# A change to a kernel

A Trainium2 kernel in Tile for eight cores. Each change is traced through the code before it is run; then its result is given, and at the end why.

## The inputs

From the reference program:

~~~python
D_MODEL = 1024
BATCH = 1
SEQ = 1024
DEPTH = 1
FOX_HEADS = 8
FOX_HEAD_DIM = 64
FOX_WIDTH = FOX_HEADS * FOX_HEAD_DIM
Q_BLOCK = 128
GLA_HEADS = 4
GLA_KEY_DIM = 64
GLA_VAL_DIM = 128
GLA_K_WIDTH = GLA_HEADS * GLA_KEY_DIM
GLA_V_WIDTH = GLA_HEADS * GLA_VAL_DIM
GLA_GATE_RANK = 16
GLA_TAU = 16.0
GLA_CHUNK = 64
POOL_WINDOWS = (2, 4, 8, 16)
POOL_GROUPS = len(POOL_WINDOWS)
POOL_GROUP_DIM = 128
POOL_WIDTH = POOL_GROUPS * POOL_GROUP_DIM
N_BRANCHES = 3
RMS_EPS = 1e-6
IN_SPLITS = (FOX_WIDTH, FOX_WIDTH, FOX_WIDTH, FOX_HEADS,
             GLA_K_WIDTH, GLA_K_WIDTH, GLA_V_WIDTH, GLA_GATE_RANK,
             POOL_WIDTH,
             FOX_WIDTH, GLA_V_WIDTH, POOL_WIDTH,
             N_BRANCHES * D_MODEL)
IN_WIDTH = sum(IN_SPLITS)
kernel_name = 'hybrid_fox_gla_pool_gated_block'
_drawn_inputs = setup_float32
def setup_float32(seed: int = 0) -> dict:
    key = jax.random.key(0)
    ks = jax.random.split(key, 18)
    f32 = jnp.float32
    def nrm(k, shape, std):
        return jax.random.normal(k, shape, f32) * std
    return {
        'x': nrm(ks[0], (BATCH, SEQ, D_MODEL), 1.0),
        'c': nrm(ks[1], (BATCH, D_MODEL), 1.0),
        'w_ada': nrm(ks[2], (DEPTH, D_MODEL, 3 * D_MODEL), 0.5 * D_MODEL ** -0.5),
        'b_ada': nrm(ks[3], (DEPTH, 3 * D_MODEL), 0.01),
        'g_pre': 1.0 + nrm(ks[4], (DEPTH, D_MODEL), 0.1),
        'g_post': 1.0 + nrm(ks[5], (DEPTH, D_MODEL), 0.1),
        'w_in': nrm(ks[6], (DEPTH, D_MODEL, IN_WIDTH), D_MODEL ** -0.5),
        'b_forget': 2.0 + nrm(ks[7], (DEPTH, FOX_HEADS), 0.5),
        'w_gla_gate': nrm(ks[8], (DEPTH, GLA_GATE_RANK, GLA_K_WIDTH), GLA_GATE_RANK ** -0.5),
        'b_gla_gate': nrm(ks[9], (DEPTH, GLA_K_WIDTH), 0.1),
        'g_gla_norm': 1.0 + nrm(ks[10], (DEPTH, GLA_V_WIDTH), 0.1),
        'w_pool': nrm(ks[11], (DEPTH, POOL_GROUPS, POOL_GROUP_DIM, POOL_GROUP_DIM), POOL_GROUP_DIM ** -0.5),
        'pool_scale': 1.0 + nrm(ks[12], (DEPTH, POOL_WIDTH), 0.1),
        'w_br_fox': nrm(ks[13], (DEPTH, FOX_WIDTH, D_MODEL), FOX_WIDTH ** -0.5),
        'w_br_gla': nrm(ks[14], (DEPTH, GLA_V_WIDTH, D_MODEL), GLA_V_WIDTH ** -0.5),
        'w_br_pool': nrm(ks[15], (DEPTH, POOL_WIDTH, D_MODEL), POOL_WIDTH ** -0.5),
        'w_out': nrm(ks[16], (DEPTH, D_MODEL, D_MODEL), D_MODEL ** -0.5),
    }
def setup_float32(seed=0):
    import zlib
    import numpy as np
    out = dict(_drawn_inputs(seed))
    spreads = {}
    factors = {'b_ada': 4.411, 'b_gla_gate': 5.77, 'g_gla_norm': 2.82, 'pool_scale': 3.156}
    for name, (base, spread) in spreads.items():
        noise = np.random.default_rng([zlib.crc32(name.encode()), seed]).standard_normal(out[name].shape)
        drawn = base * np.exp(spread * noise) if base else spread * noise
        out[name] = jnp.asarray(drawn.astype(out[name].dtype))
    for name, factor in factors.items():
        out[name] = (out[name] * factor).astype(out[name].dtype)
    return out
def setup_inputs():
    return {k: jnp.asarray(v).astype(jnp.bfloat16) for k, v in setup_float32(0).items()}
~~~

## The kernel

This version passes the check below.

~~~python
import numpy as np
import ml_dtypes
from contextlib import ExitStack
import concourse.bass as bass
from concourse import mybir
from concourse.libnrt import get_dma_mask_from_physical
from concourse.replica_groups import PhysicalAddress, logical_to_physical_core_id
BF = mybir.dt.bfloat16
F32 = mybir.dt.float32
ACTF = mybir.ActivationFunctionType
ALU = mybir.AluOpType
AX = mybir.AxisListType
GROUPS = [list(range(8))]
HEAD = ("core_a", "core_b")
ALLAX = ("core_a", "core_b", "hbm")
O_FQ, O_FK, O_FV, O_FF = 0, 512, 1024, 1536
O_GQ, O_GK, O_GV, O_LR = 1544, 1800, 2056, 2568
O_PU = 2584
O_ZF, O_ZG, O_ZP = 3096, 3608, 4120
O_M = 4632
def input_shard_spec():
    return {
        "x": (None, ALLAX, None),
        "w_ada": (None, None, ALLAX),
        "b_ada": (None, ALLAX),
        "b_forget": (None, ALLAX),
        "w_gla_gate": (None, None, HEAD),
        "b_gla_gate": (None, HEAD),
        "g_gla_norm": (None, HEAD),
        "w_pool": (None, HEAD, None, "hbm"),
        "pool_scale": (None, ALLAX),
    }
def _consts():
    idx = np.arange(128)
    ident = np.eye(128, dtype=np.float32)
    mask_s = np.where(idx[None, :] > idx[:, None], -1e30, 0.0)
    mask_t = mask_s.T
    tri = (idx[:, None] <= idx[None, :]).astype(np.float32)
    ones = np.ones((128, 128), np.float32)
    sel = np.zeros((128, 3, 128), np.float32)
    for k, r in enumerate((5, 6, 7)):
        sel[r, k, :] = 1.0
    cb = np.concatenate([ident, mask_s, mask_t, tri, ones, sel.reshape(128, 384)], axis=1)
    cf = np.concatenate([tri, ones, ident[:, :8]], axis=1)
    bands = np.zeros((4, 128, 2, 144), np.float32)
    for g, w in enumerate((2, 4, 8, 16)):
        tp = idx[:, None]
        t = np.arange(144)[None, :]
        win = ((t - w < tp) & (tp <= t)).astype(np.float32)
        eye = (tp == t).astype(np.float32)
        bands[g, :, 0] = win / np.minimum(t + 1, w) - eye
        bands[g, :, 1] = win / w - eye
    b16 = ml_dtypes.bfloat16
    return cb.astype(b16), cf.astype(np.float32), bands.reshape(4 * 128, 288).astype(b16)
def kernel(tc, ins, outs):
    nc = tc.nc
    out = outs[0]
    x, w_in = ins["x"], ins["w_in"]
    cb_np, cf_np, band_np = _consts()
    cb_d = nc.inline_tensor(cb_np, name="cb_const")
    cf_d = nc.inline_tensor(cf_np, name="cf_const")
    band_d = nc.inline_tensor(band_np, name="band_const")
    half_d = nc.inline_tensor(np.repeat(np.arange(2, dtype=np.float32), 64).reshape(128, 1), name="half_const")
    ET = mybir.EngineType
    V, A, G = nc.vector, nc.scalar, nc.gpsimd
    with (
        tc.sbuf_pool(name="const", bufs=1) as cp,
        tc.psum_pool(name="psm", bufs=8) as psm,
        ExitStack() as st,
    ):
        st.enter_context(tc.manual_schedule(engines={ET.Activation, ET.DVE, ET.PE, ET.SP, ET.Pool}))
        def small():
            return psm.tile([128, 512], F32, name="small")
        rows = cp.tile([19, 128], BF, name="rows")
        cols = cp.tile([128, 19], BF, name="cols")
        c_col, gpre, bada = cols[:, 0:8], cols[:, 8:16], cols[:, 16:19]
        cb = cp.tile([128, 8 * 128], BF, name="cb")
        ident = cp.tile([128, 128], BF, name="ident")
        cf = cp.tile([128, 264], F32, name="cf")
        band = cp.tile([128, 2, 144], BF, name="band")
        bfor = cp.tile([128, 1], BF, name="bfor")
        bgla = cp.tile([128, 1], BF, name="bgla")
        ggla = cp.tile([128, 1], BF, name="ggla")
        pscale = cp.tile([64, 1], BF, name="pscale")
        wgate = cp.tile([16, 128], BF, name="wgate")
        wpool = cp.tile([128, 64], BF, name="wpool")
        halfc = cp.tile([64, 1], F32, name="halfc")
        ident = ident[:]
        mask_s = cb[:, 128:256]
        mask_t = cb[:, 256:384]
        tri = cb[:, 384:512]
        ones = cb[:, 512:640]
        wh = cp.tile([128, 8, 512], BF, name="wh")
        wn = cp.tile([128, 8, 273], BF, name="wn")
        wpu = cp.tile([128, 8, 128], BF, name="wpu")
        wpuT = cp.tile([128, 8, 128], BF, name="wpuT")
        hT = cp.tile([128, 8, 1024], BF, name="hT")
        hT_own = cp.tile([128, 8, 128], BF, name="hT_own")
        hT_half = cp.tile([128, 8, 512], BF, name="hT_half")
        nat = cp.tile([128, 8, 192], BF, name="nat")
        gvn = cp.tile([128, 4, 128], BF, name="gvn")
        lrn = cp.tile([128, 4, 16], BF, name="lrn")
        lrT = cp.tile([16, 512], BF, name="lrT")
        wbr = cp.tile([128, 3, 4, 1024], BF, name="wbr")
        oga = [cp.tile([128, 4, 128], BF, name=f"oga{b}") for b in range(3)]
        gall = cp.tile([128, 8, 128], BF, name="gall")
        og_src = cp.tile([128, 8, 128], BF, name="og_src")
        sall = cp.tile([64, 8, 128], F32, name="sall")
        macc = cp.tile([128, 8, 128], BF, name="macc")
        x_own = cp.tile([128, 1024], BF, name="x_own")
        wmp = st.enter_context(tc.sbuf_pool(name="wmp", bufs=3, reuse_waits="tile"))
        wp = st.enter_context(tc.sbuf_pool(name="work", bufs=1, reuse_waits="tile"))
        def f4(name):
            return wp.tile([128, 1024], F32, name=name, tag="f4", bufs=4)
        def tmp(name):
            return wp.tile([128, 1024], BF, name=name, tag="tmp", bufs=3)
        def big16(name):
            return wmp.tile([128, 8, 1024], BF, name=name, tag="big16")
        hr = big16("hr")[:].rearrange("p (a b) c -> p a (b c)", a=4).rearrange("p a (r f) -> p a r f", r=8)
        wada = wp.tile([128, 8, 384], BF, name="wada", tag="ada")
        gpost = wp.tile([128, 1024], BF, name="gpost")
        def wcols(dst, off, n):
            nc.sync.dma_start(
                out=dst,
                in_=w_in[0, :, bass.ds(off, n)].rearrange("(k p) c -> p k c", p=128),
                allow_slow_non_contiguous=True,
            )
        nc.sync.dma_start(out=x_own[:], in_=x[0])
        A.dma_start(out=ident, in_=cb_d[:, 0:128])
        A.preload_act_table_set("natural_log_exp_and_others")
        nc.sync.dma_start(out=rows[0:8, :], in_=ins["c"][0, :].rearrange("(k p) -> k p", p=128))
        nc.sync.dma_start(out=wada[:], in_=ins["w_ada"][0].rearrange("(k p) c -> p k c", p=128))
        A.dma_start(out=rows[8:16, :], in_=ins["g_pre"][0, :].rearrange("(k p) -> k p", p=128))
        A.dma_start(out=rows[16:19, :], in_=ins["b_ada"][0, :].rearrange("(s p) -> s p", p=128))
        eps = cp.tile([128, 1], F32, name="eps")
        wz = cp.tile([128, 512], BF, name="wz")
        modc = cp.tile([128, 8, 3], F32, name="modc")
        G.memset(eps[:], 1e-6)
        V.memset(wz[:], 0.0)
        cc1 = ExitStack()
        cc = cc1.enter_context(tc.collective(replica_groups=GROUPS, shared_outs=[modc[:]] + [hr[:, q] for q in range(4)], sems=5))
        pid = nc.partition_id()
        head = pid // 2
        half = pid % 2
        wcols(wh[:, :, 0:64], O_ZF + pid * 64, 64)
        wcols(wh[:, :, 64:128], O_ZP + pid * 64, 64)
        nc.sync.dma_start(out=wpool[:], in_=ins["w_pool"][0, 0])
        wcols(wpu[:], O_PU + head * 128, 128)
        e_c = cp.tile([128, 8], F32, name="e_c")
        r_c = cp.tile([128, 8], F32, name="r_c")
        sc = cp.tile([128, 8], BF, name="sc")
        mcol = cp.tile([128, 3], F32, name="mcol")
        acol = cp.tile([128, 8], F32, name="acol")
        ssq = cp.tile([128, 2], F32, name="ssq")
        ssq1 = cp.tile([128, 1], F32, name="ssq1")
        rstd = cp.tile([128, 1], F32, name="rstd")
        lnt = cp.tile([128, 1], F32, name="lnt")
        eps4 = cp.tile([128, 1], F32, name="eps4")
        modf = modc[:].rearrange("p r s -> p (r s)")
        def warm(n):
            for k in range(n):
                nc.tensor.matmul(small()[:], wz[:, 0:128], wz[:], start=True, stop=True)
        qa = wp.tile([128, 1024], BF, name="qa")
        ka = wp.tile([128, 1024], BF, name="ka")
        ff = cp.tile([128, 8], F32, name="ff")
        sgn = cp.tile([128, 1], F32, name="sgn")
        zer = cp.tile([128, 8], F32, name="zer")
        lfx = cp.tile([128, 8], F32, name="lfx")
        gsc = cp.tile([128, 1], F32, name="gsc")
        bglaf = cp.tile([128, 1], F32, name="bglaf")
        nbgla = cp.tile([128, 1], F32, name="nbgla")
        bforf = cp.tile([128, 1], F32, name="bforf")
        pscf = cp.tile([64, 1], F32, name="pscf")
        G.memset(qa[64:96, :], 0.0)
        G.memset(qa[64:66, :], 1.0)
        G.memset(ka[64:96, :], 0.0)
        G.memset(ka[96:97, :], 1.0)
        G.memset(nat[:, :, 128:192], 1.0)
        G.memset(sgn[0:64, :], -1.0 / 16)
        G.memset(sgn[64:128, :], 1.0 / 16)
        G.memset(zer[:], 0.0)
        G.memset(lfx[:], 0.0)
        G.memset(eps4[:], 4e-6)
        G.memset(og_src[:], 0.0)
        warm(9)
        junk = f4("junk")
        xn = cp.tile([128, 1024], BF, name="xn")
        xT = [cp.tile([128, 512], BF, name=f"xT{q}") for q in range(2)]
        A.activation(junk[:, 0:512], x_own[:, 0:512], ACTF.Square, accum_out=ssq[:, 0:1])
        V.scalar_tensor_tensor(junk[:, 512:1024], x_own[:, 512:1024], 1.0, x_own[:, 512:1024], ALU.mult, ALU.mult, accum_out=ssq[:, 1:2])
        V.tensor_tensor(ssq1[:], ssq[:, 0:1], ssq[:, 1:2], ALU.add)
        A.activation(lnt[:], ssq1[:], ACTF.Ln, scale=1.0 / 1024, bias=eps[:])
        A.activation(rstd[:], lnt[:], ACTF.Exp, scale=-0.5)
        V.tensor_scalar(xn[:], x_own[:], rstd[:], None, ALU.mult)
        p_t = [psm.tile([128, 4, 128], BF, name="small") for q in range(2)]
        for k in range(8):
            nc.tensor.transpose(p_t[k // 4][:, k % 4, :], xn[:, k * 128:(k + 1) * 128], ident)
        V.tensor_copy(xT[0][:], p_t[0][:].rearrange("p k t -> p (k t)"))
        p_c = psm.tile([128, 19], BF, name="small")
        nc.tensor.transpose(p_c[:], rows[:], ident[0:19, 0:19])
        V.tensor_copy(cols[:], p_c[:])
        A.copy(xT[1][:], p_t[1][:].rearrange("p k t -> p (k t)"))
        A.activation(e_c[:], c_col, ACTF.Exp, scale=-1.0)
        V.tensor_scalar(e_c[:], e_c[:], 1.0, None, ALU.add)
        V.reciprocal(r_c[:], e_c[:])
        V.tensor_tensor(sc[:], r_c[:], c_col, ALU.mult)
        psm_mod = small()
        for s in range(3):
            for k in range(8):
                nc.tensor.matmul(psm_mod[:, s:s + 1], wada[:, k, s * 128:(s + 1) * 128], sc[:, k:k + 1], start=(k == 0), stop=(k == 7))
        V.tensor_tensor(mcol[:], psm_mod[:, 0:3], bada, ALU.add)
        inc = {}
        for q in (None, 0, 1, 2, 3):
            if q is None:
                inc[4] = cc.remote_dma_broadcast_einops(modc[:], mcol[:], remote_sem=cc.sems[4], repeat="R p f -> S p R f")
            else:
                inc[q] = cc.remote_dma_broadcast_einops(hr[:, q], xT[q // 2][:, (q % 2) * 256:(q % 2 + 1) * 256], remote_sem=cc.sems[q], repeat="R p f -> S p R f")
        cc.wait_inc(cc.sems[4], inc[4], acquire=[modc[:]])
        for q in range(4):
            cc.wait_inc(cc.sems[q], inc[q], acquire=[hr[:, q]])
        cc1.close()
        cc2 = ExitStack()
        cc = cc2.enter_context(tc.collective(replica_groups=GROUPS, shared_outs=[sall[:], oga[0][:], oga[1][:], gall[:]], sems=4))
        p_w = [psm.tile([128, 4, 128], BF, name="small") for q in range(2)]
        for k in range(8):
            nc.tensor.transpose(p_w[k // 4][:, k % 4, :], wpu[:, k, :], ident)
        V.tensor_copy(wpuT[:, 0:4, :], p_w[0][:])
        A.copy(wpuT[:, 4:8, :], p_w[1][:])
        warm(2)
        p_wp = small()
        for k in range(8):
            nc.tensor.matmul(p_wp[:, k * 64:(k + 1) * 64], wpuT[:, k, :], wpool[:], start=True, stop=True)
        A.copy(wn[:, :, 0:64], p_wp[:].rearrange("p (k c) -> p k c", k=8))
        wcols(wn[:, :, 64:128], O_FV + pid * 64, 64)
        wcols(wn[:, :, 128:129], O_FF + pid, 1)
        wcols(wh[:, :, 128:192], O_FQ + pid * 64, 64)
        wcols(wh[:, :, 192:256], O_FK + pid * 64, 64)
        nc.sync.dma_start(out=bfor[:], in_=ins["b_forget"][:, :].to_broadcast([128, 1]))
        wcols(wn[:, :, 257:273], O_LR, 16)
        wcols(wn[:, :, 129:257], O_GV + head * 128, 128)
        nc.sync.dma_start(out=wgate[:, 0:64], in_=ins["w_gla_gate"][0])
        nc.sync.dma_start(out=wgate[:, 64:128], in_=ins["w_gla_gate"][0])
        nc.sync.dma_start(out=bgla[0:64, :], in_=ins["b_gla_gate"][0, :].unsqueeze(1))
        nc.sync.dma_start(out=bgla[64:128, :], in_=ins["b_gla_gate"][0, :].unsqueeze(1))
        nc.sync.dma_start(out=cf[:], in_=cf_d[:])
        nc.sync.dma_start(out=cb[:], in_=cb_d[:])
        wcols(wh[:, :, 256:320], O_GQ + head * 64, 64)
        wcols(wh[:, :, 320:384], O_GK + head * 64, 64)
        wcols(wh[:, :, 384:512], O_ZG + head * 128, 128)
        landed = []
        scr = cp.tile([1, 32], BF, name="scr")
        def big_load(dst, src, probe):
            n = len(landed)
            if n >= 3:
                nc.sync.dma_start(out=scr[0:1, n:n + 1], in_=landed[n - 3])
            nc.sync.dma_start(out=dst, in_=src)
            landed.append(probe)
        wms = {}
        def load_wm(b):
            wms[b] = big16("wm")
            c0 = O_M + (2, 0, 1)[b] * 1024
            for k in range(0, 8, 2):
                big_load(wms[b][:, k:k + 2, :], w_in[0, k * 128:(k + 2) * 128, c0:c0 + 1024].rearrange("(k p) c -> p k c", p=128), wms[b][0:1, k, 0:1])
        load_wm(0)
        nc.sync.dma_start(out=band[:], in_=band_d[bass.ds(head * 128, 128), :].rearrange("p (a b) -> p a b", a=2))
        nc.sync.dma_start(out=pscale[:], in_=ins["pool_scale"][0, :].unsqueeze(1))
        nc.sync.dma_start(out=ggla[:], in_=ins["g_gla_norm"][0, :].unsqueeze(1))
        nc.sync.dma_start(out=halfc[:], in_=half_d[bass.ds(half * 64, 64), :])
        load_wm(1)
        load_wm(2)
        for b in range(3):
            w = ins[("w_br_pool", "w_br_fox", "w_br_gla")[b]][0].rearrange("(j p) d -> p j d" if b == 2 else "(p j) d -> p j d", j=4)
            for j in range(0, 4, 2):
                big_load(wbr[:, b, j:j + 2], w[:, j:j + 2], wbr[0:1, b, j, 0:1])
        big_load(gpost[:], ins["g_post"][:, :].to_broadcast([128, 1024]), gpost[0:1, 0:1])
        warm(3)
        V.scalar_tensor_tensor(acol[:], modf[:, 8:16], 1.0, gpre, ALU.add, ALU.mult)
        for k in range(8):
            src = hr[:, k // 2, :, (k % 2) * 128:(k % 2 + 1) * 128]
            dst = hT[:, k, :].rearrange("p (r t) -> p r t", r=8)
            if k in (3, 7):
                A.activation(dst, src, ACTF.Identity, scale=acol[:, k:k + 1], bias=modf[:, k:k + 1])
            else:
                V.tensor_scalar(dst, src, acol[:, k:k + 1], modf[:, k:k + 1], ALU.mult, ALU.add)
        for k in range(8):
            G.tensor_copy(hT_half[:, k, :], hT[:, k, bass.ds(half * 512, 512)])
        V.tensor_copy(hT_own[:], hT[:, :, bass.ds(pid * 128, 128)])
        gcol = cp.tile([128, 8], BF, name="gcol")
        G.tensor_copy(gcol[:], modf[:, 16:24])
        G.tensor_copy(bforf[:], bfor[:])
        G.tensor_copy(bglaf[:], bgla[:])
        G.tensor_scalar(nbgla[:], bgla[:], -1.0, None, ALU.mult)
        G.tensor_copy(pscf[:], pscale[:])
        G.tensor_copy(gsc[:], ggla[:])
        def proj(c0, c1, h, src=None):
            ps = small()
            for k in range(8):
                mv = hT[:, k, h * 512:(h + 1) * 512] if src is None else src[:, k, :]
                nc.tensor.matmul(ps[0:c1 - c0, :], wh[:, k, c0:c1], mv, start=(k == 0), stop=(k == 7))
            return ps
        p_z = [small(), small()]
        for kq in range(4):
            for h in range(2):
                for k in range(2 * kq, 2 * kq + 2):
                    nc.tensor.matmul(p_z[h][:], wh[:, k, 0:128], hT[:, k, h * 512:(h + 1) * 512], start=(k == 0), stop=(k == 7))
        szp = wp.tile([64, 1024], BF, name="szp")[:]
        szf = wp.tile([64, 1024], BF, name="szf")[:]
        A.preload_act_table_set("silu_and_others")
        for h in range(2):
            A.activation(szp[:, h * 512:(h + 1) * 512], p_z[h][64:128, :], ACTF.Silu)
            A.activation(szf[:, h * 512:(h + 1) * 512], p_z[h][0:64, :], ACTF.Silu)
        A.preload_act_table_set("natural_log_exp_and_others")
        def nat_pair(t):
            ps = small()
            for i in range(2):
                for k in range(8):
                    nc.tensor.matmul(ps[:, i * 129:(i + 1) * 129], hT[:, k, (t + i) * 128:(t + i + 1) * 128], wn[:, k, 0:129], start=(k == 0), stop=(k == 7))
            psv = ps[:, 0:258].rearrange("p (i c) -> p i c", i=2)
            V.tensor_copy(ff[:, t:t + 2], psv[:, :, 128])
            A.copy(nat[:, t:t + 2, 0:128], psv[:, :, 0:128])
        def gv_pair(t):
            ps = small()
            for i in range(2):
                for k in range(8):
                    nc.tensor.matmul(ps[:, i * 144:(i + 1) * 144], hT_half[:, k, (t + i) * 128:(t + i + 1) * 128], wn[:, k, 129:273], start=(k == 0), stop=(k == 7))
            psv = ps[:, 0:288].rearrange("p (i c) -> p i c", i=2)
            V.tensor_copy(lrn[:, t:t + 2, :], psv[:, :, 128:144])
            A.copy(gvn[:, t:t + 2, :], psv[:, :, 0:128])
        fill_ps = {}
        tg = wp.tile([128, 3, 8, 128], BF, name="tg", tag="ada")
        def fill_mm(b, q):
            ps = fill_ps[b, q] = small()
            for e in range(4):
                col = (q * 4 + e) * 128
                for k in range(8):
                    nc.tensor.matmul(ps[:, e * 128:(e + 1) * 128], wms[b][:, k, col:col + 128], hT_own[:, k, :], start=(k == 0), stop=(k == 7))
        def fill_out(b, q, eng=None):
            dst, src = tg[:, b, q * 4:(q + 1) * 4, :], fill_ps[b, q][:].rearrange("p (a b) -> p a b", a=4)
            if eng is A:
                A.copy(dst, src)
            else:
                V.tensor_copy(dst, src)
        def fqk(h):
            hs = slice(h * 512, (h + 1) * 512)
            p_fqk = proj(128, 256, h)
            A.mul(qa[0:64, hs], p_fqk[0:64, :], 0.125)
            A.copy(ka[0:64, hs], p_fqk[64:128, :])
        for t in range(0, 8, 2):
            nat_pair(t)
        fa = cp.tile([128, 8], F32, name="fa")
        fm = cp.tile([128, 8], F32, name="fm")
        lf = cp.tile([128, 8], F32, name="lf")
        A.activation(fa[:], ff[:], ACTF.Abs, bias=bforf[:])
        A.activation(fa[:], fa[:], ACTF.Exp, scale=-1.0)
        A.activation(fa[:], fa[:], ACTF.Ln, bias=1.0)
        V.tensor_scalar(fm[:], ff[:], bforf[:], 0.0, ALU.add, ALU.min)
        V.tensor_tensor(lf[:], fm[:], fa[:], ALU.subtract)
        V.tensor_tensor_scan(lfx[:, 1:8], lf[:, 0:7], zer[:, 0:7], 0.0, ALU.add, ALU.add)
        gv_pair(0)
        gv_pair(2)
        p_f = small()
        nc.tensor.matmul(p_f[:, 0:8], cf[:, 0:128], lf[:], start=True, stop=False)
        nc.tensor.matmul(p_f[:, 0:8], cf[:, 128:256], lfx[:], start=False, stop=True)
        hl = cp.tile([128, 8, 2], BF, name="hl")
        V.tensor_scalar(hl[:, :, 0], p_f[:, 0:8], -1.0, None, ALU.mult)
        V.scalar_tensor_tensor(hl[:, :, 1], p_f[:, 0:8], -1.0, hl[:, :, 0], ALU.mult, ALU.subtract)
        p_lr = psm.tile([16, 4, 128], BF, name="small")
        for c in range(4):
            nc.tensor.transpose(p_lr[:, c, :], lrn[:, c, :], ident)
        V.tensor_copy(lrT[:], p_lr[:].rearrange("p c t -> p (c t)"))
        nm = cp.tile([128, 8], BF, name="nm")
        nm2 = cp.tile([128, 4, 2], F32, name="nm2")
        def s_pass(i):
            w = (i + 1) * 128
            for hh, h in enumerate(range(0, w, 512)):
                ps = small()
                e = min(w, h + 512)
                diag = e == w
                nc.tensor.matmul(ps[:, 0:e - h], qa[0:66, i * 128:(i + 1) * 128], ka[0:66, h:e], start=True, stop=not diag, skip_group_check=True)
                if diag:
                    nc.tensor.matmul(ps[:, w - 128 - h:w - h], ident, mask_s, start=False, stop=True, skip_group_check=True)
                dst = nm[:, i:i + 1] if i < 4 else nm2[:, i - 4, hh:hh + 1]
                V.tensor_reduce(dst, ps[:, 0:e - h], AX.X, ALU.max, negate=True)
        def nm_row(h):
            p_nm = small()
            for i in range(4):
                nc.tensor.matmul(p_nm[0:1, i * 128:(i + 1) * 128], nm[:, 4 * h + i:4 * h + i + 1], ident, start=True, stop=True)
            A.copy(qa[96:97, h * 512:(h + 1) * 512], p_nm[0:1, :])
        pT = [wp.tile([128, 1024 - j * 128], BF, name=f"pT{j}") for j in range(8)]
        def st_pass(j, h):
            lo = j * 128
            a, e = max(lo, h * 512), (h + 1) * 512
            ps = small()
            diag = a == lo
            nc.tensor.matmul(ps[:, 0:e - a], ka[0:97, lo:lo + 128], qa[0:97, a:e], start=True, stop=not diag, skip_group_check=True)
            if diag:
                nc.tensor.matmul(ps[:, 0:128], ident, mask_t, start=False, stop=True, skip_group_check=True)
            A.activation(pT[j][:, a - lo:e - lo], ps[:, 0:e - a], ACTF.Exp)
        fqk(0)
        p_gl = small()
        nc.tensor.matmul(p_gl[:], wgate[:], lrT[:], start=True, stop=True)
        ga = f4("ga")[:, 0:512]
        gm = f4("gm")[:, 0:512]
        A.activation(ga, p_gl[:], ACTF.Abs, bias=bglaf[:])
        A.activation(gm, p_gl[:], ACTF.Relu, scale=-1.0, bias=nbgla[:])
        A.activation(ga, ga, ACTF.Exp, scale=-1.0)
        A.activation(ga, ga, ACTF.Ln, bias=1.0)
        cum = f4("cum")[:, 0:512].rearrange("p (a b) -> p a b", a=4)
        V.tensor_tensor_scan(cum.rearrange("p a b -> p (a b)"), gm, ga, 0.0, ALU.add, ALU.add)
        rel = f4("rel")[:, 0:512].rearrange("p (a b) -> p a b", a=4)
        relf = rel.rearrange("p a b -> p (a b)")
        V.tensor_tensor(rel, cum, cum[:, :, 63:64].to_broadcast([128, 4, 128]), ALU.subtract)
        V.tensor_scalar(relf, relf, -1280.0, 1280.0, ALU.max, ALU.min)
        dif = cp.tile([64, 4, 4], F32, name="dif")
        dec = cp.tile([64, 4, 4], F32, name="dec")
        last = cum[0:64, :, 127]
        mid = cum[0:64, :, 63]
        G.tensor_copy(dif[:, 0, 0:1], cum[0:64, 0, 127:128])
        G.tensor_tensor(dif[:, 0, 1:4], cum[0:64, 1:4, 127], cum[0:64, 0:3, 127], ALU.subtract)
        G.tensor_tensor(dif[:, 1, :], last, mid, ALU.subtract)
        G.tensor_copy(dif[:, 2, 0:1], cum[0:64, 0, 63:64])
        G.tensor_tensor(dif[:, 2, 1:4], cum[0:64, 1:4, 63], cum[0:64, 0:3, 127], ALU.subtract)
        G.tensor_copy(dif[:, 3, :], mid)
        p_qk = proj(256, 384, 0, hT_half)
        A.activation(relf, relf, ACTF.Exp, scale=sgn[:])
        A.activation(dec[:], dif[:], ACTF.Exp, scale=-1.0 / 16)
        qq = wp.tile([64, 512], BF, name="qq")
        kk = wp.tile([64, 512], BF, name="kk")
        V.tensor_tensor(kk[:], p_qk[64:128, :], relf[64:128, :], ALU.mult)
        V.scalar_tensor_tensor(qq[:], p_qk[0:64, :], 0.125, relf[0:64, :], ALU.mult, ALU.mult)
        fqk(1)
        for h in range(2):
            p_hl = small()
            for i in range(4):
                nc.tensor.matmul(p_hl[0:2, i * 128:(i + 1) * 128], hl[:, 4 * h + i, :], ident, start=True, stop=True)
            A.copy(ka[64:66, h * 512:(h + 1) * 512], p_hl[0:2, :])
        p_zg = proj(384, 512, 0, hT_half)
        zgr = wp.tile([128, 512], BF, name="zgr")
        A.copy(zgr[:], p_zg[:])
        for i in range(4):
            s_pass(i)
        p_kt = psm.tile([128, 4, 64], BF, name="small")
        for c in range(4):
            nc.tensor.transpose(p_kt[:, c, :], kk[:, c * 128:(c + 1) * 128], cb[0:64, 0:64])
        kkn = wp.tile([128, 4, 64], BF, name="kkn")
        V.tensor_copy(kkn[:], p_kt[:])
        s_pass(4)
        s_pass(5)
        nm_row(0)
        p_u = small()
        for c in range(4):
            nc.tensor.matmul(p_u[0:64, c * 128:(c + 1) * 128], kkn[:, c, :], gvn[:, c, :], start=True, stop=True)
        ub = f4("ub")[0:64, 0:512].rearrange("p (a b) -> p a b", a=4)
        V.tensor_tensor(ub, p_u[0:64, :].rearrange("p (a b) -> p a b", a=4), dec[:, 1, :].unsqueeze(2).to_broadcast([64, 4, 128]), ALU.mult)
        for c in range(1, 4):
            V.scalar_tensor_tensor(ub[:, c, :], ub[:, c - 1, :], dec[:, 0, c:c + 1], ub[:, c, :], ALU.mult, ALU.add)
        inc_s = cc.remote_dma_broadcast_einops(sall[:], ub[:, 3, :], remote_sem=cc.sems[3], repeat="R p f -> S p R f")
        op_s = tmp("op_s")[0:64, :]
        for h in range(2):
            p_d = small()
            for i in range(4 * h, 4 * h + 4):
                o = (i % 4) * 128
                nc.tensor.matmul(p_d[0:64, o:o + 128], nat[:, i, 0:64], band[:, min(i, 1), 0:128], start=(o == 0), stop=True, skip_group_check=True)
                if i:
                    nc.tensor.matmul(p_d[0:64, o:o + 16], nat[:, i - 1, 0:64], band[:, min(i - 1, 1), 128:144], start=False, stop=True, skip_group_check=True)
            A.activation(op_s[:, h * 512:(h + 1) * 512], p_d[0:64, :], ACTF.Identity, scale=pscf[:])
        s_pass(6)
        s_pass(7)
        V.tensor_tensor(nm[:, 4:8], nm2[:, :, 0], nm2[:, :, 1], ALU.min)
        for j in range(4):
            st_pass(j, 0)
        p_sc = small()
        for c in range(4):
            nc.tensor.matmul(p_sc[:, c * 128:(c + 1) * 128], kk[:, c * 128:(c + 1) * 128], qq[:, c * 128:(c + 1) * 128], start=True, stop=True)
        scm = tmp("scm")[:, 0:512].rearrange("p (a b) -> p a b", a=4)
        V.tensor_tensor(scm, p_sc[:].rearrange("p (a b) -> p a b", a=4), tri.unsqueeze(1).to_broadcast([128, 4, 128]), ALU.mult)
        sb = wp.tile([64, 3, 128], BF, name="sb")
        V.tensor_tensor(sb[:], ub[:, 0:3, :], dec[:, 2, 1:4].unsqueeze(2).to_broadcast([64, 3, 128]), ALU.mult)
        V.tensor_tensor(szp, op_s, szp, ALU.mult)
        pat = dict(rearrange="R (p j) (S t) -> S (R p) j t", sizes={"j": 4, "t": 128})
        inc_p = cc.remote_dma_broadcast_einops(oga[0][:], szp, remote_sem=cc.sems[0], **pat)
        cc.wait_inc(cc.sems[3], inc_s, acquire=[sall[:]])
        fill_mm(0, 0)
        nm_row(1)
        fill_out(0, 0)
        for j in range(8):
            st_pass(j, 1)
        sin = cp.tile([64, 1, 128], F32, name="sin")
        sin3 = wp.tile([64, 4, 128], BF, name="sin3")
        V.tensor_scalar(sin[:], sall[:, bass.ds(head * 2, 1), :], halfc[:], None, ALU.mult)
        V.tensor_tensor(sin3[:], sin[:].to_broadcast([64, 4, 128]), dec[:, 3, :].unsqueeze(2).to_broadcast([64, 4, 128]), ALU.mult)
        rl = f4("rl")
        rl0 = f4("rl0")[0:64, :]
        ft1 = tmp("ft1")[0:64, :]
        def pv(h):
            js = range(4 * h + 4)
            hs = slice(h * 512, (h + 1) * 512)
            p_pv = small()
            for j in js:
                a, e = max(j * 128, h * 512), (h + 1) * 512
                nc.tensor.matmul(p_pv[:, a - h * 512:], nat[:, j, 64:192], pT[j][:, a - j * 128:e - j * 128], start=(j == 0), stop=(j == js[-1]), skip_group_check=True)
            A.activation(rl[64:128, hs], p_pv[64:128, :], ACTF.Ln)
            A.activation(rl0[:, hs], rl[64:128, hs], ACTF.Exp, scale=-1.0)
            V.tensor_tensor(ft1[:, hs], p_pv[0:64, :], rl0[:, hs], ALU.mult)
        pv(0)
        fill_mm(0, 1)
        wout = big16("wout")
        for h in range(2):
            for k in range(0, 8, 4):
                big_load(wout[:, k:k + 4, h * 512:(h + 1) * 512], ins["w_out"][0, k * 128:(k + 4) * 128, h * 512:(h + 1) * 512].rearrange("(k p) d -> p k d", p=128), wout[0:1, k, h * 512:h * 512 + 1])
        fill_out(0, 1)
        pv(1)
        V.tensor_tensor(szf, ft1, szf, ALU.mult)
        inc_f = cc.remote_dma_broadcast_einops(oga[1][:], szf, remote_sem=cc.sems[1], **pat)
        p_og = small()
        for c in range(4):
            nc.tensor.matmul(p_og[:, c * 128:(c + 1) * 128], gvn[:, c, :], scm[:, c, :], start=(c == 0), stop=False, skip_group_check=True)
        for c in range(1, 4):
            nc.tensor.matmul(p_og[:, c * 128:(c + 1) * 128], sb[:, c - 1, :], qq[:, c * 128:(c + 1) * 128], start=False, stop=False, skip_group_check=True)
        for c in range(4):
            nc.tensor.matmul(p_og[:, c * 128:(c + 1) * 128], sin3[:, c, :], qq[:, c * 128:(c + 1) * 128], start=False, stop=True, skip_group_check=True)
        osq = tmp("osq")[:, 0:512]
        grs = f4("grs")[:, 0:512]
        gt1 = tmp("gt1")[:, 0:512]
        A.activation(osq, p_og[:], ACTF.Square)
        fill_mm(1, 0)
        fill_out(1, 0)
        p_ss = small()
        nc.tensor.matmul(p_ss[:], ones, osq, start=True, stop=True)
        A.activation(grs, p_ss[:], ACTF.Ln, scale=1.0 / 128, bias=eps[:])
        A.activation(grs, grs, ACTF.Exp, scale=-0.5)
        V.scalar_tensor_tensor(gt1, p_og[:], gsc[:], grs, ALU.mult, ALU.mult)
        fill_mm(1, 1)
        fill_out(1, 1)
        A.preload_act_table_set("silu_and_others")
        A.activation(zgr[:], zgr[:], ACTF.Silu)
        V.tensor_tensor(og_src[:, bass.ds(half * 4, 4), :], gt1.rearrange("p (c t) -> p c t", c=4), zgr[:].rearrange("p (c t) -> p c t", c=4), ALU.mult)
        inc_g = cc.remote_dma_broadcast_einops(gall[:], og_src[:].rearrange("p s t -> p (s t)"), remote_sem=cc.sems[2], rearrange="R p (S t) -> S p R t", sizes={"t": 128})
        cc.wait_inc(cc.sems[0], inc_p, acquire=[oga[0][:]])
        cc.wait_inc(cc.sems[1], inc_f, acquire=[oga[1][:]])
        cc.wait_inc(cc.sems[2], inc_g, acquire=[gall[:]])
        cc2.close()
        A.activation(tg[:, 0], tg[:, 0], ACTF.Tanh, scale=0.5)
        A.activation(tg[:, 1], tg[:, 1], ACTF.Tanh, scale=0.5)
        fill_mm(2, 0)
        fill_out(2, 0)
        fill_mm(2, 1)
        fill_out(2, 1)
        A.activation(tg[:, 2], tg[:, 2], ACTF.Tanh, scale=0.5)
        A.preload_act_table_set("natural_log_exp_and_others")
        gg = f4("gg")
        for h in range(2):
            hs = slice(h * 512, (h + 1) * 512)
            pg = small()
            for k in range(4):
                nc.tensor.matmul(pg[:, k * 128:(k + 1) * 128], gcol[:, 4 * h + k:4 * h + k + 1].to_broadcast([128, 128]), ident, start=True, stop=True)
            V.tensor_tensor(gg[:, hs], pg[:], gpost[:, hs], ALU.mult)
        ytmp = tmp("ytmp")[:].rearrange("p (a b) -> p a b", a=8)
        for b in range(3):
            if b == 2:
                V.tensor_copy(oga[2][:].unsqueeze(1), gall[:].rearrange("p (h u) t -> p u h t", u=2)[:, bass.ds(pid // 4, 1), :, :])
            for q in range(2):
                ps = small()
                for e in range(4):
                    dt = q * 4 + e
                    for j in range(4):
                        nc.tensor.matmul(ps[:, e * 128:(e + 1) * 128], wbr[:, b, j, dt * 128:(dt + 1) * 128], oga[b][:, j, :], start=(j == 0), stop=(j == 3))
                sl = slice(q * 4, q * 4 + 4)
                dst = macc if b == 0 else ytmp
                V.scalar_tensor_tensor(dst[:, sl, :], tg[:, b, sl, :], 1.0, ps[:].rearrange("p (a b) -> p a b", a=4), ALU.add, ALU.mult)
                if b:
                    V.tensor_tensor(macc[:, sl, :], ytmp[:, sl, :], macc[:, sl, :], ALU.add)
        mT = macc
        oss = cp.tile([128, 3], F32, name="oss")
        os1 = cp.tile([128, 1], F32, name="os1")
        ors = cp.tile([128, 1], F32, name="ors")
        junk2 = wp.tile([128, 512], BF, name="junk2")
        ft = f4("ft")
        p_out = [small() for q in range(3)]
        cuts = [(0, 512), (512, 768), (768, 1024)]
        for q, (a, e) in enumerate(cuts):
            for k in range(8):
                nc.tensor.matmul(p_out[q][:, 0:e - a], mT[:, k, :], wout[:, k, a:e], start=(k == 0), stop=(k == 7))
        for q, (a, e) in enumerate(cuts):
            A.activation(junk2[:, 0:e - a], p_out[q][:, 0:e - a], ACTF.Square, scale=1.0 / 32, accum_out=oss[:, q:q + 1])
            if q < 2:
                V.tensor_tensor(ft[:, a:e], p_out[q][:, 0:e - a], gg[:, a:e], ALU.mult)
        V.tensor_scalar(os1[:], oss[:, 0:1], oss[:, 1:2], oss[:, 2:3], ALU.add, ALU.add)
        V.tensor_tensor(ft[:, 768:1024], p_out[2][:, 0:256], gg[:, 768:1024], ALU.mult)
        A.activation(ors[:], os1[:], ACTF.Ln, bias=eps4[:])
        A.activation(ors[:], ors[:], ACTF.Exp, scale=-0.5)
        fin = wp.tile([128, 1024], BF, name="fin")
        for q in range(4):
            qs = slice(q * 256, (q + 1) * 256)
            V.scalar_tensor_tensor(fin[:, qs], ft[:, qs], ors[:], x_own[:, qs], ALU.mult, ALU.add)
        every = big16("every")
        with tc.collective(replica_groups=GROUPS, shared_outs=[every[:]], sems=4) as cc:
            recv = cc.sems
            for arm in tc.SwitchCoreId([ET.Pool, ET.SP], n=128):
                rank = arm.logical % 8
                base = arm.logical - rank
                home = [PhysicalAddress.from_phys(logical_to_physical_core_id(base + r, arm.node_id_4), node_id=arm.node_id_4) for r in range(8)]
                masks = [get_dma_mask_from_physical(home[r].phys, home[0].phys) for r in range(8)]
                total = sum(bin(m).count("1") for m in masks[1:])
                for q in range(4):
                    if rank == 0:
                        cc.wait_entry_barrier(synchronizes=[every[:]])
                        break
                    cc.remote_dma(every[:, rank, q * 256:(q + 1) * 256], fin[:, q * 256:(q + 1) * 256], remote_sem=recv[q], pid=home[0].pnc, routing_id=home[0].rid, dma_engine_mask=masks[rank])
                if rank == 0:
                    nc.sync.dma_start(out=out[0, 0:128, 0:512], in_=fin[:, 0:512])
                    nc.sync.dma_start(out=out[0, 0:128, 512:1024], in_=fin[:, 512:1024])
                    for q in range(4):
                        qs = slice(q * 256, (q + 1) * 256)
                        cc.wait_inc(recv[q], total, acquire=[every[:, 1:8, qs]])
                        nc.sync.dma_start(out=out[0, 128:1024, qs].rearrange("(r p) d -> p r d", p=128), in_=every[:, 1:8, qs])
~~~

## The check

Each version is built for the chip and then run in the instruction-level simulator with its race detector on. The run must end, and the outputs must be finite and agree with the reference within bounds. A version can fail by a data race, a semaphore race, a deadlock, NaN or inf, wrong values, a read of memory that it has not written, or a refusal by the build. The simulator fills memory that was never written with NaN and refuses most reads of bytes that still belong to an earlier tile. Tile gives a tile its slot at its first write; tiles of one tag take their slots in the order in which the code first writes them, while other ready work may be reordered; a deadlock over slots is found when the kernel is built.

## Change 1, to the kernel above

~~~diff
--- before.py
+++ after.py
@@ -126,12 +126,12 @@
                 allow_slow_non_contiguous=True,
             )
         nc.sync.dma_start(out=x_own[:], in_=x[0])
+        A.dma_start(out=rows[0:8, :], in_=ins["c"][0, :].rearrange("(k p) -> k p", p=128))
         A.dma_start(out=ident, in_=cb_d[:, 0:128])
+        nc.sync.dma_start(out=wada[:], in_=ins["w_ada"][0].rearrange("(k p) c -> p k c", p=128))
+        G.dma_start(out=rows[8:16, :], in_=ins["g_pre"][0, :].rearrange("(k p) -> k p", p=128))
+        G.dma_start(out=rows[16:19, :], in_=ins["b_ada"][0, :].rearrange("(s p) -> s p", p=128))
         A.preload_act_table_set("natural_log_exp_and_others")
-        nc.sync.dma_start(out=rows[0:8, :], in_=ins["c"][0, :].rearrange("(k p) -> k p", p=128))
-        nc.sync.dma_start(out=wada[:], in_=ins["w_ada"][0].rearrange("(k p) c -> p k c", p=128))
-        A.dma_start(out=rows[8:16, :], in_=ins["g_pre"][0, :].rearrange("(k p) -> k p", p=128))
-        A.dma_start(out=rows[16:19, :], in_=ins["b_ada"][0, :].rearrange("(s p) -> s p", p=128))
         eps = cp.tile([128, 1], F32, name="eps")
         wz = cp.tile([128, 512], BF, name="wz")
         modc = cp.tile([128, 8, 3], F32, name="modc")
@@ -144,8 +144,6 @@
         half = pid % 2
         wcols(wh[:, :, 0:64], O_ZF + pid * 64, 64)
         wcols(wh[:, :, 64:128], O_ZP + pid * 64, 64)
-        nc.sync.dma_start(out=wpool[:], in_=ins["w_pool"][0, 0])
-        wcols(wpu[:], O_PU + head * 128, 128)
         e_c = cp.tile([128, 8], F32, name="e_c")
         r_c = cp.tile([128, 8], F32, name="r_c")
         sc = cp.tile([128, 8], BF, name="sc")
@@ -154,7 +152,6 @@
         ssq = cp.tile([128, 2], F32, name="ssq")
         ssq1 = cp.tile([128, 1], F32, name="ssq1")
         rstd = cp.tile([128, 1], F32, name="rstd")
-        lnt = cp.tile([128, 1], F32, name="lnt")
         eps4 = cp.tile([128, 1], F32, name="eps4")
         modf = modc[:].rearrange("p r s -> p (r s)")
         def warm(n):
@@ -186,11 +183,10 @@
         junk = f4("junk")
         xn = cp.tile([128, 1024], BF, name="xn")
         xT = [cp.tile([128, 512], BF, name=f"xT{q}") for q in range(2)]
-        A.activation(junk[:, 0:512], x_own[:, 0:512], ACTF.Square, accum_out=ssq[:, 0:1])
-        V.scalar_tensor_tensor(junk[:, 512:1024], x_own[:, 512:1024], 1.0, x_own[:, 512:1024], ALU.mult, ALU.mult, accum_out=ssq[:, 1:2])
+        A.activation(junk[:, 0:512], x_own[:, 0:512], ACTF.Square, scale=1.0 / 32, accum_out=ssq[:, 0:1])
+        V.scalar_tensor_tensor(junk[:, 512:1024], x_own[:, 512:1024], 1.0 / 1024, x_own[:, 512:1024], ALU.mult, ALU.mult, accum_out=ssq[:, 1:2])
         V.tensor_tensor(ssq1[:], ssq[:, 0:1], ssq[:, 1:2], ALU.add)
-        A.activation(lnt[:], ssq1[:], ACTF.Ln, scale=1.0 / 1024, bias=eps[:])
-        A.activation(rstd[:], lnt[:], ACTF.Exp, scale=-0.5)
+        G.tensor_scalar(rstd[:], ssq1[:], 1e-6, -0.5, ALU.add, ALU.pow)
         V.tensor_scalar(xn[:], x_own[:], rstd[:], None, ALU.mult)
         p_t = [psm.tile([128, 4, 128], BF, name="small") for q in range(2)]
         for k in range(8):
@@ -210,7 +206,7 @@
                 nc.tensor.matmul(psm_mod[:, s:s + 1], wada[:, k, s * 128:(s + 1) * 128], sc[:, k:k + 1], start=(k == 0), stop=(k == 7))
         V.tensor_tensor(mcol[:], psm_mod[:, 0:3], bada, ALU.add)
         inc = {}
-        for q in (None, 0, 1, 2, 3):
+        for q in (0, None, 1, 2, 3):
             if q is None:
                 inc[4] = cc.remote_dma_broadcast_einops(modc[:], mcol[:], remote_sem=cc.sems[4], repeat="R p f -> S p R f")
             else:
@@ -221,23 +217,18 @@
         cc1.close()
         cc2 = ExitStack()
         cc = cc2.enter_context(tc.collective(replica_groups=GROUPS, shared_outs=[sall[:], oga[0][:], oga[1][:], gall[:]], sems=4))
-        p_w = [psm.tile([128, 4, 128], BF, name="small") for q in range(2)]
-        for k in range(8):
-            nc.tensor.transpose(p_w[k // 4][:, k % 4, :], wpu[:, k, :], ident)
-        V.tensor_copy(wpuT[:, 0:4, :], p_w[0][:])
-        A.copy(wpuT[:, 4:8, :], p_w[1][:])
-        warm(2)
-        p_wp = small()
-        for k in range(8):
-            nc.tensor.matmul(p_wp[:, k * 64:(k + 1) * 64], wpuT[:, k, :], wpool[:], start=True, stop=True)
-        A.copy(wn[:, :, 0:64], p_wp[:].rearrange("p (k c) -> p k c", k=8))
+        scr = cp.tile([1, 32], BF, name="scr")
+        scrf = cp.tile([1, 1], F32, name="scrf")
+        nc.sync.dma_start(out=scrf[:], in_=mcol[0:1, 0:1])
+        wcols(wh[:, :, 128:192], O_FQ + pid * 64, 64)
+        wcols(wh[:, :, 192:256], O_FK + pid * 64, 64)
         wcols(wn[:, :, 64:128], O_FV + pid * 64, 64)
         wcols(wn[:, :, 128:129], O_FF + pid, 1)
-        wcols(wh[:, :, 128:192], O_FQ + pid * 64, 64)
-        wcols(wh[:, :, 192:256], O_FK + pid * 64, 64)
+        wcols(wpu[:], O_PU + head * 128, 128)
+        nc.sync.dma_start(out=wpool[:], in_=ins["w_pool"][0, 0])
         nc.sync.dma_start(out=bfor[:], in_=ins["b_forget"][:, :].to_broadcast([128, 1]))
+        wcols(wn[:, :, 129:257], O_GV + head * 128, 128)
         wcols(wn[:, :, 257:273], O_LR, 16)
-        wcols(wn[:, :, 129:257], O_GV + head * 128, 128)
         nc.sync.dma_start(out=wgate[:, 0:64], in_=ins["w_gla_gate"][0])
         nc.sync.dma_start(out=wgate[:, 64:128], in_=ins["w_gla_gate"][0])
         nc.sync.dma_start(out=bgla[0:64, :], in_=ins["b_gla_gate"][0, :].unsqueeze(1))
@@ -248,7 +239,6 @@
         wcols(wh[:, :, 320:384], O_GK + head * 64, 64)
         wcols(wh[:, :, 384:512], O_ZG + head * 128, 128)
         landed = []
-        scr = cp.tile([1, 32], BF, name="scr")
         def big_load(dst, src, probe):
             n = len(landed)
             if n >= 3:
@@ -345,6 +335,17 @@
             p_fqk = proj(128, 256, h)
             A.mul(qa[0:64, hs], p_fqk[0:64, :], 0.125)
             A.copy(ka[0:64, hs], p_fqk[64:128, :])
+        fqk(0)
+        fqk(1)
+        p_w = [psm.tile([128, 4, 128], BF, name="small") for q in range(2)]
+        for k in range(8):
+            nc.tensor.transpose(p_w[k // 4][:, k % 4, :], wpu[:, k, :], ident)
+        V.tensor_copy(wpuT[:, 0:4, :], p_w[0][:])
+        A.copy(wpuT[:, 4:8, :], p_w[1][:])
+        p_wp = small()
+        for k in range(8):
+            nc.tensor.matmul(p_wp[:, k * 64:(k + 1) * 64], wpuT[:, k, :], wpool[:], start=True, stop=True)
+        A.copy(wn[:, :, 0:64], p_wp[:].rearrange("p (k c) -> p k c", k=8))
         for t in range(0, 8, 2):
             nat_pair(t)
         fa = cp.tile([128, 8], F32, name="fa")
@@ -396,7 +397,12 @@
             if diag:
                 nc.tensor.matmul(ps[:, 0:128], ident, mask_t, start=False, stop=True, skip_group_check=True)
             A.activation(pT[j][:, a - lo:e - lo], ps[:, 0:e - a], ACTF.Exp)
-        fqk(0)
+        p_qk = proj(256, 384, 0, hT_half)
+        for h in range(2):
+            p_hl = small()
+            for i in range(4):
+                nc.tensor.matmul(p_hl[0:2, i * 128:(i + 1) * 128], hl[:, 4 * h + i, :], ident, start=True, stop=True)
+            A.copy(ka[64:66, h * 512:(h + 1) * 512], p_hl[0:2, :])
         p_gl = small()
         nc.tensor.matmul(p_gl[:], wgate[:], lrT[:], start=True, stop=True)
         ga = f4("ga")[:, 0:512]
@@ -421,32 +427,28 @@
         G.tensor_copy(dif[:, 2, 0:1], cum[0:64, 0, 63:64])
         G.tensor_tensor(dif[:, 2, 1:4], cum[0:64, 1:4, 63], cum[0:64, 0:3, 127], ALU.subtract)
         G.tensor_copy(dif[:, 3, :], mid)
-        p_qk = proj(256, 384, 0, hT_half)
+        for i in range(4):
+            s_pass(i)
         A.activation(relf, relf, ACTF.Exp, scale=sgn[:])
         A.activation(dec[:], dif[:], ACTF.Exp, scale=-1.0 / 16)
         qq = wp.tile([64, 512], BF, name="qq")
         kk = wp.tile([64, 512], BF, name="kk")
         V.tensor_tensor(kk[:], p_qk[64:128, :], relf[64:128, :], ALU.mult)
         V.scalar_tensor_tensor(qq[:], p_qk[0:64, :], 0.125, relf[0:64, :], ALU.mult, ALU.mult)
-        fqk(1)
-        for h in range(2):
-            p_hl = small()
-            for i in range(4):
-                nc.tensor.matmul(p_hl[0:2, i * 128:(i + 1) * 128], hl[:, 4 * h + i, :], ident, start=True, stop=True)
-            A.copy(ka[64:66, h * 512:(h + 1) * 512], p_hl[0:2, :])
         p_zg = proj(384, 512, 0, hT_half)
         zgr = wp.tile([128, 512], BF, name="zgr")
         A.copy(zgr[:], p_zg[:])
-        for i in range(4):
-            s_pass(i)
+        nm_row(0)
+        s_pass(4)
+        s_pass(5)
         p_kt = psm.tile([128, 4, 64], BF, name="small")
         for c in range(4):
             nc.tensor.transpose(p_kt[:, c, :], kk[:, c * 128:(c + 1) * 128], cb[0:64, 0:64])
         kkn = wp.tile([128, 4, 64], BF, name="kkn")
         V.tensor_copy(kkn[:], p_kt[:])
-        s_pass(4)
-        s_pass(5)
-        nm_row(0)
+        s_pass(6)
+        s_pass(7)
+        V.tensor_tensor(nm[:, 4:8], nm2[:, :, 0], nm2[:, :, 1], ALU.min)
         p_u = small()
         for c in range(4):
             nc.tensor.matmul(p_u[0:64, c * 128:(c + 1) * 128], kkn[:, c, :], gvn[:, c, :], start=True, stop=True)
@@ -464,9 +466,6 @@
                 if i:
                     nc.tensor.matmul(p_d[0:64, o:o + 16], nat[:, i - 1, 0:64], band[:, min(i - 1, 1), 128:144], start=False, stop=True, skip_group_check=True)
             A.activation(op_s[:, h * 512:(h + 1) * 512], p_d[0:64, :], ACTF.Identity, scale=pscf[:])
-        s_pass(6)
-        s_pass(7)
-        V.tensor_tensor(nm[:, 4:8], nm2[:, :, 0], nm2[:, :, 1], ALU.min)
         for j in range(4):
             st_pass(j, 0)
         p_sc = small()
@@ -480,8 +479,8 @@
         pat = dict(rearrange="R (p j) (S t) -> S (R p) j t", sizes={"j": 4, "t": 128})
         inc_p = cc.remote_dma_broadcast_einops(oga[0][:], szp, remote_sem=cc.sems[0], **pat)
         cc.wait_inc(cc.sems[3], inc_s, acquire=[sall[:]])
+        nm_row(1)
         fill_mm(0, 0)
-        nm_row(1)
         fill_out(0, 0)
         for j in range(8):
             st_pass(j, 1)
@@ -540,6 +539,7 @@
         cc.wait_inc(cc.sems[1], inc_f, acquire=[oga[1][:]])
         cc.wait_inc(cc.sems[2], inc_g, acquire=[gall[:]])
         cc2.close()
+        G.tensor_copy(oga[2][:].unsqueeze(1), gall[:].rearrange("p (h u) t -> p u h t", u=2)[:, bass.ds(pid // 4, 1), :, :])
         A.activation(tg[:, 0], tg[:, 0], ACTF.Tanh, scale=0.5)
         A.activation(tg[:, 1], tg[:, 1], ACTF.Tanh, scale=0.5)
         fill_mm(2, 0)
@@ -547,7 +547,6 @@
         fill_mm(2, 1)
         fill_out(2, 1)
         A.activation(tg[:, 2], tg[:, 2], ACTF.Tanh, scale=0.5)
-        A.preload_act_table_set("natural_log_exp_and_others")
         gg = f4("gg")
         for h in range(2):
             hs = slice(h * 512, (h + 1) * 512)
@@ -557,8 +556,6 @@
             V.tensor_tensor(gg[:, hs], pg[:], gpost[:, hs], ALU.mult)
         ytmp = tmp("ytmp")[:].rearrange("p (a b) -> p a b", a=8)
         for b in range(3):
-            if b == 2:
-                V.tensor_copy(oga[2][:].unsqueeze(1), gall[:].rearrange("p (h u) t -> p u h t", u=2)[:, bass.ds(pid // 4, 1), :, :])
             for q in range(2):
                 ps = small()
                 for e in range(4):
@@ -577,7 +574,7 @@
         junk2 = wp.tile([128, 512], BF, name="junk2")
         ft = f4("ft")
         p_out = [small() for q in range(3)]
-        cuts = [(0, 512), (512, 768), (768, 1024)]
+        cuts = [(0, 512), (512, 896), (896, 1024)]
         for q, (a, e) in enumerate(cuts):
             for k in range(8):
                 nc.tensor.matmul(p_out[q][:, 0:e - a], mT[:, k, :], wout[:, k, a:e], start=(k == 0), stop=(k == 7))
@@ -586,12 +583,12 @@
             if q < 2:
                 V.tensor_tensor(ft[:, a:e], p_out[q][:, 0:e - a], gg[:, a:e], ALU.mult)
         V.tensor_scalar(os1[:], oss[:, 0:1], oss[:, 1:2], oss[:, 2:3], ALU.add, ALU.add)
-        V.tensor_tensor(ft[:, 768:1024], p_out[2][:, 0:256], gg[:, 768:1024], ALU.mult)
-        A.activation(ors[:], os1[:], ACTF.Ln, bias=eps4[:])
-        A.activation(ors[:], ors[:], ACTF.Exp, scale=-0.5)
+        G.tensor_scalar(ors[:], os1[:], 4e-6, -0.5, ALU.add, ALU.pow)
         fin = wp.tile([128, 1024], BF, name="fin")
         for q in range(4):
             qs = slice(q * 256, (q + 1) * 256)
+            if q == 3:
+                V.tensor_tensor(ft[:, 896:1024], p_out[2][:, 0:128], gg[:, 896:1024], ALU.mult)
             V.scalar_tensor_tensor(fin[:, qs], ft[:, qs], ors[:], x_own[:, qs], ALU.mult, ALU.add)
         every = big16("every")
         with tc.collective(replica_groups=GROUPS, shared_outs=[every[:]], sems=4) as cc:
~~~

### Trace

1. The diff in order, without judgement.
 - Head DMAs: `rows[0:8]` moves to the A queue, `rows[8:16]` and `rows[16:19]` to G, and `wada` stays on SP.
 - The `wpool` and `wpu` loads move from inside cc1 to after cc2 opens.
 - `lnt` is dropped. `ssq` is now scaled to a mean, and `rstd` comes from a G `pow`.
 - The broadcast order becomes `(0, None, 1, 2, 3)`.
 - The `p_w`/`p_wp` block moves after `fqk(0)`, `fqk(1)` and loses `warm(2)`. `scrf` is new, `scr` is created earlier, and the wcols are reordered.
 - `p_qk` and the two `p_hl` move before `p_gl`. `s_pass(0..3)`, `nm_row(0)` and `s_pass(4..7)` move earlier, as does the `nm` min. `nm_row(1)` goes before `fill_mm(0, 0)`.
 - The `oga[2]` copy moves to G, right after `cc2.close()`. One table preload is dropped.
 - `cuts` becomes 512/384/128, `ors` comes from a G `pow`, and the last `ft` slice is made inside the `fin` loop.

2. Head DMAs. Rows 0-7, 8-15 and 16-18 are disjoint and together fill `rows[19,128]`, which `nc.tensor.transpose(p_c[:], rows[:], ident[0:19, 0:19])` reads whole. Three completions from two queues must all be waited for; issue order would not give that, but the transpose is a tracked reader of all three writes, so Tile emits a wait for each. The G DMAs are plain BF to BF, with no cast or transpose. Legal on SWDGE.

3. The first statistic. A gives the sum of (x/32)^2 = x^2/1024 over columns 0-511. V gives x*(1/1024)*x over 512-1023. `ssq1` is therefore the mean square, and `G.tensor_scalar(rstd[:], ssq1[:], 1e-6, -0.5, ALU.add, ALU.pow)` gives (mean + 1e-6)^-0.5, the same as exp(-0.5·ln(sum/1024 + 1e-6)). The base is positive, so there is no NaN. The operands are [128,1] F32 in SBUF, which Pool can reach. Is `pow` allowed on Pool? The Trainium skill does not say; nothing printed refuses it, so some build risk remains. V's `xn` reads `rstd` across engines under a Tile wait.
   `eps` is still read by `grs`. `eps4` is written and never read, which is harmless. `lnt` has no other user.

4. Could G stall in a cycle there? G's earlier work includes two DMAs and memsets, and has no wait on anything later. The `pow` waits for V's add, which waits for A's Square and V's own op, both fed by `x_own`. No link leads back to G's later work.

5. Broadcast order. `inc[q]` uses `cc.sems[q]` and `modc` uses `cc.sems[4]`, with one semaphore per destination. The five waits take `inc[4]` and then `inc[0..3]`, each on its own semaphore. Swapping the first two issues changes no count, and all eight cores run the same order. `xT[0]` is complete before `mcol` and needs nothing from it.

6. `scrf`: `nc.sync.dma_start(out=scrf[:], in_=mcol[0:1, 0:1])` is F32 to F32, 4 bytes, a throttle holding SP until `mcol` exists. Could SP hold something that `mcol` needs? `mcol` needs `wada` (earlier on SP), `sc` from `cols` (A and G DMAs) and `bada`. All come before it. No cycle. `scr` is created before `big_load`'s first use.

7. Moved weights. `wpu` and `wpool` are now loaded after `scrf`; their readers, the `p_w` transposes and `p_wp`, come after `fqk(1)`. `wn[:, :, 0:64]` is written by `A.copy` before `nat_pair(0)`, which reads `wn[:, k, 0:129]`: columns 0-63 from A, 64-127 FV, 128 FF. All are written. `gv_pair` reads 129-272, covered by GV (129-256) and LR (257-272).
   `fqk` reads `wh` 128-255, loaded before. It writes rows 0-63 of `qa` and `ka`, apart from the memset rows 64-96.

8. Does tag `big16` (3 slots) deadlock? Order: `hr`, `wm` 0, 1, 2, `wout`, `every`. `wm` 2 waits on SP for `hr`'s readers, the `hT` ops. They need `acol` and `hr`, both from earlier work, and no SP load issued after `load_wm(2)`. `wpu` and `wpool` lie before it as well. `wout` follows `wms[0]`'s last use, `fill_mm(0, 1)`, and that order is untouched. Closed.

9. PSUM, 8 one-bank slots under tag `small`. The longest new hold is `p_qk`: after it come two `p_hl`, one `p_gl` and four `s_pass` tiles, so it makes eight together. The ninth, `p_zg`, needs a release. `p_hl`'s readers are A copies and `p_gl`'s are A's Abs and Relu, all before it. `kk` and `qq`, which read `p_qk`, are also written before `p_zg`. Their inputs: `relf` from A's Exp, whose chain is `p_gl`, scan, `rel`, with no PE work after `p_zg`. V reaches `kk` after the four reduces, whose matmuls precede `p_zg` on PE. No tile in the new order needs a slot whose reader stands after it in the code.
   Two `p_w` plus `p_wp` sit after `fqk(1)`, and their readers follow at once.

10. Are the `s_pass` inputs ready? `s_pass(0)` reads `qa[0:66, 0:128]` and `ka[0:66, 0:128]`: rows 0-63 from `fqk`, `qa` 64-65 the memset ones, `ka` 64-65 from the `p_hl` copies now ahead of it. `s_pass(7)` has w = 1024, so halves 0 and 512 read all of `ka`, written by both `fqk` calls and both `p_hl` copies. `hl` is formed before `p_lr`. Columns 0-3 of `nm` come from i = 0..3 before `nm_row(0)`; `nm2[:, 0..3, 0..1]` from i = 4..7 before the min; `nm_row(1)` reads `nm` 4-7 after it.
   `nm_row(0)` writes `qa[96:97, 0:512]`, a row that `s_pass` does not read. `st_pass(0..3, 0)` comes later, and `st_pass(j, 1)` follows `nm_row(1)`.

11. f4 (4 slots): `junk`, `ga`, `gm`, `cum`, `rel`, `ub`, ... first writes keep their order. `ub` takes a freed slot with `cum` and `rel` still among the live ones; `junk` and `ga` are finished by then. `tmp` keeps `op_s`, `scm`, `ft1`, `osq`, `gt1`, `ytmp`. `tg` follows `wada`'s last read.

12. `G.tensor_copy(oga[2][:].unsqueeze(1), gall...)`: SBUF to SBUF, [128,1,4,128] both sides. 8 = 4·h + u, with u chosen by `pid // 4`, 0 or 1. It stands after `cc.wait_inc(cc.sems[2], inc_g, acquire=[gall[:]])`, so Tile has the acquire as a tracked write before G's read. PE's b == 2 matmuls read `oga[2]` under a wait. Each partition stays with its own Pool core. The next G instruction is the `ors` pow, whose inputs do not come from G, so the warning about Pool cores running ahead of each other does not apply.

13. Tables. After `silu_and_others` the remaining A functions are Silu, Tanh, Square and copies; Ln and Exp for `ors` are gone. Tanh ran under that same set before the change. Square is among the cheap functions; the skill's ScalarE page says that cheap functions fill every set and that a pass normally loads a missing one. Dropping the preload removes nothing needed.

14. Tail. Widths 512, 384 and 128 fill 1024 and fit a bank. `ft` 0-511 and 512-895 come from q = 0, 1, and 896-1023 is written at fin's q = 3 before its read of 768-1023. fin q = 2 reads 512-767, already present. `oss` columns sum all 1024 squares; the final pow is (os1 + 4e-6)^-0.5, equal to the old Ln/Exp pair.

15. Weighing. No slot cycle, unwritten read, unordered access or changed count follows from the steps. The riskiest new access is G's read of `gall`, closed by the `acquire=[gall[:]]` wait. The open item is `pow` on Pool at build, with no line against it. The forecast is a pass.

Verdict before the run: it passes the check (chance of passing: 85 in 100).

### Result

The version was refused by the build.

~~~text
AssertionError: tensor_scalar on nc.gpsimd: op0=add and op1=pow must each be one of bypass, add, subtract, mult, max, min, is_equal, is_gt, is_ge, is_le, is_lt, the Pool engine's TENSOR_SCALAR op set (neuron-cc: NCC_IXCG966 "Instruction engine check failed (Pool)"; a bit-vector op pair is a Vector-engine-only form there, NCC_IBIR766). not_equal and the bit-vector ops run on nc.vector.tensor_scalar; divide, pow, mod and abs_max on neither engine's tensor_scalar
~~~

## Trying a fix

The message refuses a Pool `tensor_scalar` whose pair is op0=add, op1=pow; `pow` is outside Pool's listed set. Change 1 wrote that pair twice: `G.tensor_scalar(rstd[:], ssq1[:], 1e-6, -0.5, ALU.add, ALU.pow)` at the head and the same form with 4e-6 for `ors`. Step 3 left this open as a build risk and read it as allowed. The message excludes `pow` from the Vector form too, so moving the lines to V cures nothing. A repair has to supply (mean + epsilon)^-0.5 by another route: Ln with the epsilon tile as bias, then Exp with scale -0.5, on A. `ssq1` is already a mean, so Ln takes no 1/1024. The tail Ln follows Silu and Tanh, so the dropped `natural_log_exp_and_others` preload has to return with it.

~~~diff
--- before.py
+++ after.py
@@ -187,5 +187,6 @@
         V.scalar_tensor_tensor(junk[:, 512:1024], x_own[:, 512:1024], 1.0 / 1024, x_own[:, 512:1024], ALU.mult, ALU.mult, accum_out=ssq[:, 1:2])
         V.tensor_tensor(ssq1[:], ssq[:, 0:1], ssq[:, 1:2], ALU.add)
-        G.tensor_scalar(rstd[:], ssq1[:], 1e-6, -0.5, ALU.add, ALU.pow)
+        A.activation(rstd[:], ssq1[:], ACTF.Ln, bias=eps[:])
+        A.activation(rstd[:], rstd[:], ACTF.Exp, scale=-0.5)
         V.tensor_scalar(xn[:], x_own[:], rstd[:], None, ALU.mult)
         p_t = [psm.tile([128, 4, 128], BF, name="small") for q in range(2)]
@@ -548,4 +549,5 @@
         fill_out(2, 1)
         A.activation(tg[:, 2], tg[:, 2], ACTF.Tanh, scale=0.5)
+        A.preload_act_table_set("natural_log_exp_and_others")
         gg = f4("gg")
         for h in range(2):
@@ -584,5 +586,6 @@
                 V.tensor_tensor(ft[:, a:e], p_out[q][:, 0:e - a], gg[:, a:e], ALU.mult)
         V.tensor_scalar(os1[:], oss[:, 0:1], oss[:, 1:2], oss[:, 2:3], ALU.add, ALU.add)
-        G.tensor_scalar(ors[:], os1[:], 4e-6, -0.5, ALU.add, ALU.pow)
+        A.activation(ors[:], os1[:], ACTF.Ln, bias=eps4[:])
+        A.activation(ors[:], ors[:], ACTF.Exp, scale=-0.5)
         fin = wp.tile([128, 1024], BF, name="fin")
         for q in range(4):
~~~

No `pow` remains. `eps` and `eps4` are filled by G memsets before use, both Ln inputs are positive means, and each Exp rewrites its own [128,1] tile under a tracked dependence. No tile, slot or semaphore count is added. The refusal came while the code was being traced, so the moved weight loads, the PSUM order and G's copy of `gall` have not yet been tested. Their orders close on recount, which leaves a moderate hidden risk. Chance of passing: 85 in 100.

The patched version passed the check.

The pass confirms that the two `pow` calls were the only thing the build refused, and that the moved loads, the PSUM order and G's copy of `gall` hold in the check; it was not run on a chip. The patch cures the fault. It gives up the move of both inverse roots to Pool and the dropped preload. The try's "has to return" is too strong: the Trainium skill's ScalarE page says that a compiler pass puts a table load before every activation that needs one, and no run tested the patch without the preload.

## Why change 1 failed

The deciding rule comes from the build's message: an op that a Pool `tensor_scalar` takes has to be in that engine's set for the instruction, whatever the dtype, shape, memory or sign of the base. Before the change ScalarE's `ACTF.Ln` and `ACTF.Exp` made both `rstd` and `ors`, so no ALU power was asked of any engine. Which of the two lines was met is not said; the first in code order, `rstd`, is likely.

On a chip. The build refuses this version, so no program exists and nothing reaches a chip.

The trace in hindsight. Step 3 went wrong. It asked "Is `pow` allowed on Pool?", answered that "nothing printed refuses it", and went on with only "some build risk". Its operand check covered dtype, shape, memory and the sign of the base, but not the op set. Step 15 repeated it: "The open item is `pow` on Pool at build, with no line against it". That was the right place, weighed too lightly.

The printed code gave a sign. The passing kernel never uses `ALU.pow`; it takes all three inverse roots (`rstd`, `grs`, `ors`) through `ACTF.Ln` and `ACTF.Exp`, and its only `G.tensor_scalar` uses `ALU.mult`. That does not prove a refusal, but it left the new op unsupported by any line, at two sites; step 14 approved the second by its algebra alone.

Step 15 also named G's read of `gall` as the riskiest new access. The patched version keeps that copy and passes.

Three slips had no effect on the result. Step 12's "8 = 4·h + u" is wrong: with `u=2` the slot of `gall` is 2·h + u, h from 0 to 3. Step 11 calls `cum` and `rel` live at `ub`, but their last reads (the `dif` ops and `qq`) come before `ub` in the code. Step 13 lists copies on A after the second `silu_and_others` preload, and none follow it.

To carry over. When a change gives an engine an ALU op that the passing code does not use on that engine in that instruction, check the op against that engine's set for that instruction before its arithmetic; for `tensor_scalar`, `pow` is refused on both Pool and Vector.
